# A change to a kernel

A Trainium2 kernel in raw Bass. Each change is traced through the code before it is run; then its result is given, and at the end why.

## The inputs

From the reference program:

~~~python
D_MODEL = 1024
BATCH = 1
SEQ = 512
DEPTH = 1
DEC_BATCH = 8
DEC_SEQ = 1
PAST_LEN = 1024
PAGE_SIZE = 128
D_RNN = D_MODEL
LRU_BLOCKS = 16
LRU_BW = D_RNN // LRU_BLOCKS
CONV_W = 4
LRU_C = 8.0
N_HEADS = 8
HEAD_DIM = 64
N_KV = 2
GROUP = N_HEADS // N_KV
D_Q = N_HEADS * HEAD_DIM
D_KV = N_KV * HEAD_DIM
ROPE_DIM = HEAD_DIM // 4
ROPE_THETA = 500000.0
CMP_LEN = 32
CMP_STRIDE = 16
CMP_HID = 256
SLC_BLOCK = 64
N_SEL = 16
WINDOW = 512
Q_BLOCK = 64
N_EXPERTS = 32
TOP_K = 4
D_FF = D_MODEL
SWIGLU_LIMIT = 7.0
SWIGLU_ALPHA = 1.702
EPS = 1e-6
NEG = -1e30
BIG = 1e30
kernel_name = 'hawk_nsa_moe_step'
~~~

The reference program's inputs, by name, type and shape:

~~~text
x_prompt: float32 [1, 512, 1024]
x_sample: float32 [8, 1, 1024]
page_table: int32 [8, 8]
cache_k_cmp: float32 [1, 80, 128, 2, 64]
cache_v_cmp: float32 [1, 80, 128, 2, 64]
cache_k_slc: float32 [1, 80, 128, 2, 64]
cache_v_slc: float32 [1, 80, 128, 2, 64]
cache_k_win: float32 [1, 8, 512, 2, 64]
cache_v_win: float32 [1, 8, 512, 2, 64]
state_h: float32 [1, 8, 1024]
state_conv: float32 [1, 8, 3, 1024]
g_mix: float32 [1, 1024]
w_in: float32 [1, 1024, 5400]
conv_w: float32 [1, 4, 1024]
conv_b: float32 [1, 1024]
lru_wa: float32 [1, 16, 64, 64]
lru_ba: float32 [1, 16, 64]
lru_wx: float32 [1, 16, 64, 64]
lru_bx: float32 [1, 16, 64]
lru_lambda: float32 [1, 1024]
g_q: float32 [1, 64]
g_k_cmp: float32 [1, 64]
g_k_slc: float32 [1, 64]
g_k_win: float32 [1, 64]
cmp_pos_k: float32 [1, 32, 64]
cmp_w1_k: float32 [1, 32, 64, 256]
cmp_w2_k: float32 [1, 256, 64]
cmp_pos_v: float32 [1, 32, 64]
cmp_w1_v: float32 [1, 32, 64, 256]
cmp_w2_v: float32 [1, 256, 64]
w_proj_a: float32 [1, 1024, 1024]
w_proj_b: float32 [1, 512, 1024]
w_out: float32 [1, 1024, 1024]
g_ffn: float32 [1, 1024]
router_w: float32 [1, 1024, 32]
router_b: float32 [1, 32]
exp_w_up: float32 [1, 32, 1024, 2048]
exp_b_up: float32 [1, 32, 2048]
exp_w_down: float32 [1, 32, 1024, 1024]
exp_b_down: float32 [1, 32, 1024]
~~~

## The kernel

This version passes the check below. Parts that the changes do not touch are left out, as marked.

~~~python
from contextlib import ExitStack
import math
import numpy as np
import concourse.bass as bass
from concourse import mybir
ALU = mybir.AluOpType
ACT = mybir.ActivationFunctionType
AX = mybir.AxisListType.X
F32 = mybir.dt.float32
I32 = mybir.dt.int32
U32 = mybir.dt.uint32
F32R = mybir.dt.float32r
P = 128
D = 1024
KD = D // P
NPR = 512
NSA = 8
NT = NPR + NSA
HN = NT // 2
QT_N = NPR // P
TT = QT_N + 1
PAST = 1024
PAGE = 128
NPG = PAST // PAGE
NPAGES = NSA * NPG
HD = 64
NKV = 2
NG = 4
NH = NKV * NG
NROW = NSA * NH
NHN = NH + 3 * NKV
QC = NH * HD
KVC = 6 * NKV * HD
TC = QC + KVC + 3 * NH
LP = 8
NCH = 32
CHS = PAST // 16
CF = 256
WIN = 512
# ... lines 40 to 51 left out
NSLOT = 6
ROUTER_IN = 80
VC = 3 * NKV * HD
# ... lines 55 to 71 left out
def build(nc, d):
    ctx = ExitStack()
    with ctx:
# ... lines 75 to 83 left out
        slab, slab_r = both("slab", KD * TC)
        xn_st, xn_r = both("xn", KD * NT)
        xn = xn_st[:, :].rearrange("p (k t) -> p k t", k=KD)
        wide, wide_r = both("wide", TT * (QC + KVC + 3 * NH))
        qraw = wide[:, 0:TT * QC].rearrange("p (t c) -> p t c", t=TT)
        kvraw = wide[:, TT * QC:].rearrange("p (t c) -> p t c", t=TT)
        qT = sb("qT", [P, NG, NT])
        kT = sb("kT", [P, 3, NT])
        oT_st = sb("oT", [P, NG * NT])
        oT = oT_st[:, :].rearrange("p (g t) -> p g t", g=NG)
        ident = sb("ident", [P, P])
        SMALL = 1670
        small = sb("small", [P, SMALL])
        bank = ctx.enter_context(nc.psum_tensor("bank", [P, 8, 512], F32))
# ... lines 98 to 113 left out
        selv = part(2)
        rmat = part(NROW)
        emat = part(NROW)
# ... lines 117 to 120 left out
        pagetab = part(NPAGES)
# ... lines 122 to 127 left out
        stat = part(32)
# ... lines 129 to 133 left out
        slot_of, count_of, order_of, j = {}, {}, {}, 0
        loads = [0] * NSLOT
        for name, n in ring_plan():
            slot_of[name], order_of[name] = j % NSLOT, j
            assert j % NSLOT + n <= NSLOT
            if n == 1 and name != "vwin":
                loads[j % NSLOT] += 1
                count_of[name] = 16 * loads[j % NSLOT]
# ... lines 142 to 145 left out
        def chunk(name, n=1):
            s = slot_of[name]
            return ring[:, s * SLOT:(s + n) * SLOT]
        def w8(name):
            return chunk(name).rearrange("p (k n) -> p k n", k=KD)
        xsq = ring[:, 4 * SLOT:4 * SLOT + KD * NT].rearrange("p (k t) -> p k t", k=KD)
        rstd = ring[:, 4 * SLOT + KD * NT:4 * SLOT + KD * NT + NT]
        wtok = slab[:, :].rearrange("p (k n) -> p k n", k=KD)
        A = slab[:, 0:4 * NT].rearrange("p (m t) -> p m t", m=4)
        V = slab[:, 4 * NT:8 * NT].rearrange("p (m t) -> p m t", m=4)
        IX = slab[:, 8 * NT:12 * NT].rearrange("p (m t) -> p m t", m=4)
        Y = slab[:, 12 * NT:20 * NT].rearrange("p (m t) -> p m t", m=KD)
        gh = slab[:, 0:4096].rearrange("p (v f h c) -> p v f h c", v=2, f=2, h=2)
        p1c = slab[:, 4096:5120].rearrange("p (b c) -> p b c", b=2)
        hrep = slab[:, 5120:5632].rearrange("p (f h r c) -> p f h r c", f=2, h=2, r=4)
        ghp = slab[:, 5632:6144].rearrange("p (v f c) -> p v f c", v=2, f=2)[:, :, :, 0:64]
        ckT = slab[:, 4096:4608]
# ... lines 163 to 169 stand in the diff
        gain = oT_st[:, NHN * HD:2 * NHN * HD].rearrange("p (h c) -> p h c", h=NHN)
        bd = oT_st[:, 0:2 * KD * P].rearrange("p (x m c) -> p x m c", x=2, m=KD)
        qf = qraw[:, :, :].rearrange("p t c -> p (t c)")
        xpp = qf[:, 0:2 * 515].rearrange("p (b c) -> p b c", b=2)
        xc = qf[:, 1030:1030 + 2 * NT].rearrange("p (b c) -> p b c", b=2)
        xp = qf[:, 0:LP * 66 * 2].rearrange("p (v l c) -> p v l c", v=2, l=LP)
        w2 = qf[:, 1056:1056 + 2 * 2 * 3 * HD].rearrange("p (v f c) -> p v f c", v=2, f=2)
        ckTp = qf[:, 2016:2048]
        cvp = qf[:, 2048:2560].rearrange("p (v g e) -> p v g e", v=2, g=4)
# ... lines 179 to 184 stand in the diff
        sg = slab[:, 4160:4160 + 2 * NT].rearrange("p (b t) -> p b t", b=2)
        mb = slab[:, 5200:5200 + NT]
        sq_rows = oT_st[:, 0:D]
        xm = slab[:, 5120:5120 + 3 * D].rearrange("p (b n) -> p b n", b=3)
        tn = slab[:, 8288:8288 + 2048].rearrange("p (b n) -> p b n", b=2)
        kvf = kvraw[:, :, :].rearrange("p t c -> p (t c)")
# ... lines 191 to 197 left out
        gffn = qf[:, 0:D]
        bdn = qf[0:NE, D:2 * D]
        rw = oT_st[:, 0:0]
        qtf = qT[:, :, :].rearrange("p g t -> p (g t)")
# ... lines 202 to 218 left out
        GX = [slab[:, b * D:(b + 1) * D] for b in (0, 1)]
        XT = [slab[:, (2 + b) * D:(3 + b) * D].rearrange("p (k t) -> p k t", k=KD) for b in (0, 1)]
        HH, HL = [slab_r[:, (4 + b) * D:(5 + b) * D].rearrange("p (k t) -> p k t", k=KD) for b in (0, 1)]
        HHf = slab_r[:, 4 * D:5 * D].bitcast(F32)
        YR = [slab[:, (6 + b) * D:(7 + b) * D] for b in (0, 1)]
        AA = [slab[:, 8192 + b * 512:8704 + b * 512] for b in (0, 1)]
        UU = [slab[:, 9216 + b * 512:9728 + b * 512] for b in (0, 1)]
# ... lines 226 to 231 left out
        S = {n: sem(n) for n in """
# ... lines 233 to 236 left out
            xsk_in xsv_in xsv_in_pool kslc_in vslc_in w2_in
            cs_done p1_copied gh_raw xp_ready vt_done cp_done pp_copied ghp_raw gh_gelu hrep_ready ck_done ck_copied ck_act
            att_s att_max att_p att_pc att_ce att_cs att_ta att_pa att_pv att_o rec_free vwin_in
            smp_pe smp_dve smp_act smp_max smask_in bias_ready u_ready ua_ready
# ... lines 241 to 246 left out
        y0_out = [sem(f"y0_out{b}") for b in range(3)]
        x_in, wtok_in = ([sem(f"{n}{c}") for c in range(4)] for n in ("x_in", "wtok_in"))
        ring_in = [sem(f"ring_in{i}") for i in range(NSLOT)]
        block = ctx.enter_context(nc.Block())
# ... lines 251 to 261 stand in the diff
            return ring[:, eslot[c] * SLOT:(eslot[c] + 1) * SLOT]
        def expert_slot_low(c):
            return ring_r[:, eslot[c] * SLOT:(eslot[c] + 1) * SLOT]
        def split(x):
            return x.rearrange("p (h t) -> p h t", h=2)
        def fraction(k):
            return P if k < QT_N else NSA
        frees = {"ar0": (S["ar_done"], 4), "ag0": (S["ag_done"], 4), "ar1": (S["ar_done"], 8), "ag1": (S["ag_done"], 8),
                 "xsk": (S["cs_done"], 4), "w1k": (S["cp_done"], 2), "xsv": (S["cs_done"], 8), "w1v": (S["cp_done"], 4),
                 "kslc": (S["smp_pe"], 2), "vslc": (S["smp_pe"], 9), "kwin": (S["smp_pe"], 3), "vwin": (S["smp_pe"], 7),
# ... lines 272 to 275 left out
        before = {}
# ... lines 277 to 283 left out
        def some_pages(eng, dst, pool, signal, first, n):
            with eng.Fori(first // 4, (first + n) // 4) as i:
                rows = [eng.value_load(pagetab[0:1, bass.ds(4 * i + u, 1)].bitcast(I32), min_val=0, max_val=d["n_phys"] - 1)
                        for u in range(4)]
                for u, page in enumerate(rows):
                    eng.dma_start(dst[:, bass.ds((4 * i + u) * P, P)], pool[bass.ds(page * P, P), :]).then_inc(signal, 16)
        @block.sync
        def _(sp):
# ... lines 292 to 298 left out
            def load(name, src):
                slots_free(name)
                sp.dma_start(chunk(name)[:, 0:src.shape[1]], src).then_inc(ring_in[slot_of[name]], 16)
            def load_pages(name, pool, signal, pages=NPAGES):
                slots_free(name)
                some_pages(sp, chunk(name, 2), pool, signal, 0, pages)
# ... lines 305 to 317 left out
            sp.dma_start(chunk("kwin").rearrange("p (n k) -> p n k", n=NSA), d["k_win"])\
                .then_inc(ring_in[slot_of["kwin"]], 16)
# ... lines 320 to 334 left out
            def expert_chunk(e, c):
                dst = ring[:, eslot[c] * SLOT:(eslot[c] + 1) * SLOT]
                if c < 4:
                    q = order[c]
                    src = d["w_up"][bass.ds(e * D, D), q * 512:(q + 1) * 512].rearrange("(k p) n -> p k n", p=P)
                    dst = dst.rearrange("p (k n) -> p k n", k=KD)
                else:
                    src = d["w_down"][bass.ds(e * D + (c - 4) * 512, 512), :].rearrange("(f p) n -> p f n", p=P)
                    dst = dst.rearrange("p (f n) -> p f n", f=4)
                sp.dma_start(dst, src).then_inc(ring_in[eslot[c]], 16)
# ... lines 345 to 360 left out
        def _(pe):
            mm = pe.matmul
# ... lines 363 to 411 left out
            for m in range(KD):
                for name, pair, done, freed in (("ar", 0, "ar_done", "ar_copied"), ("ag", 1, "ag_done", "ag_gelu")):
                    name += str(m // 4)
                    if m % 4 == 0:
                        pe.wait_ge(ring_in[slot_of[name]], count_of[name])
# ... lines 417 to 429 left out
            def hidden_samples(v):
                xs = chunk(("xsk", "xsv")[v], 2).rearrange("p (g l c) -> p g l c", g=NPAGES, l=2 * LP)
                w1 = chunk(("w1k", "w1v")[v]).rearrange("p (x l f) -> p x l f", x=2, l=LP)
                if v == 0:
                    pe.wait_ge(S["xsk_in"], 16 * NPAGES)
                else:
                    pe.wait_ge(S["xsv_in"], 8 * NPAGES)
                    pe.wait_ge(S["xsv_in_pool"], 8 * NPAGES)
                name = ("w1k", "w1v")[v]
                pe.wait_ge(ring_in[slot_of[name]], count_of[name])
# ... lines 440 to 464 left out
            for t in range(QT_N):
                r = pe.transpose(bank[:, 7, t * P:(t + 1) * P], kvraw[:, t, VC:VC + P], ident[:, :])
# ... lines 467 to 475 left out
            for x in range(4):
                f, h = divmod(x, 2)
                a, b = pads[h]
                mm(bank[:, 0, :], w2[:, 0, f, a:b], gh[:, 0, f, h, :], start=x == 0, stop=x == 3)
            for x in range(4):
                f, h = divmod(x, 2)
                a, b = pads[h]
                r = mm(bank[:, 1, 0:32], w2[:, 0, f, a:b], ghp[:, 0, f, h * 32:(h + 1) * 32], start=x == 0, stop=x == 3)
            r.then_inc(S["ck_done"], 1)
            pe.wait_ge(S["gh_gelu"], 4)
            for t in range(4):
                for h in range(2):
                    for f in range(2):
                        mm(bank[:, 2, t * P + h * HD:t * P + (h + 1) * HD], gh[:, 1, f, h, t * P:(t + 1) * P],
                           w2[:, 1, f, HD:2 * HD], start=f == 0, stop=f == 1)
            pe.wait_ge(S["hrep_ready"], 1)
            for h in range(2):
                for f in range(2):
                    r = mm(bank[:, 3, h * HD:(h + 1) * HD], hrep[:, f, h, :, :].rearrange("p r c -> p (r c)"),
                           w2[:, 1, f, HD:2 * HD], start=f == 0, stop=f == 1)
            r.then_inc(S["ck_done"], 1)
            def scores(i):
                kind, qt, b, g = items[i]
                if kind == "out":
                    return
                if i >= 2 and items[i - 2][0] == "full":
                    pe.wait_ge(S["att_p"], n_full[i - 2])
                elif i >= 2 and items[i - 2][0] == "cmp":
                    pe.wait_ge(S["att_pc"], n_cmp[i - 2])
                s0 = 2 * (i % 2)
                q = slice(qt * P, (qt + 1) * P)
                for kv in range(NKV):
                    r0 = slice(HD * kv, HD * (kv + 1))
                    if kind == "cmp":
                        for gg in range(NG):
                            r = mm(bank[:, s0 + kv, gg * 32:gg * 32 + 32], qT[r0, gg, q], ckTp[r0, :], start=True, stop=True)
                    else:
                        r = mm(bank[:, s0 + kv, 0:(qt + 1) * P], qT[r0, g, q], kT[r0, b, 0:(qt + 1) * P],
                               start=True, stop=True)
                r.then_inc(S["att_s"], 1)
# ... lines 516 to 522 stand in the diff
                    pe.wait_ge(S["att_pc"], n_cmp[i])
                if i >= 1:
# ... lines 525 to 531 stand in the diff
                        r = pe.transpose(bank[:, 4, kv * P:(kv + 1) * P], PR[:, i % 2, 0, kv * P:(kv + 1) * P], ident[:, :])
                else:
                    for kv in range(NKV):
                        for t in range(qt + 1):
                            r = pe.transpose(bank[:, 4 + kv, t * P:(t + 1) * P], PR[:, i % 2, kv, t * P:(t + 1) * P],
                                             ident[:, :])
                r.then_inc(S["att_pa"], 1)
            def values(i):
                kind, qt, b, g = items[i]
                if kind == "out":
                    return
                pe.wait_ge(S["att_ta"], i + 1)
                if n_v[i] >= 3:
                    pe.wait_ge(S["att_o"], n_v[i] - 2)
                o = 6 + n_v[i] % 2
                if kind == "cmp":
                    for kv in range(NKV):
                        r = mm(bank[:, o, kv * 256:(kv + 1) * 256], PT[:, i % 2, 0, kv * P:(kv + 1) * P],
                               cvp[:, kv, :, :].rearrange("p g e -> p (g e)"), start=True, stop=True)
                else:
                    for kv in range(NKV):
                        for t in range(qt + 1):
                            c = VC + b * P + kv * HD
# ... lines 555 to 612 stand in the diff
                    pe.wait_ge(S["vwin_in"], 16 * NSA)
                else:
# ... lines 615 to 621 stand in the diff
                c = slice((m % 4) * P, (m % 4 + 1) * P)
                for x, (name, done, ks) in enumerate((("ga", "ga_done", KD), ("pa", "pa_done", KD),
                                                      ("gb", "gb_done", KD), ("pb", "pb_done", NG))):
                    name += str(m // 4)
                    if m % 4 == 0:
                        pe.wait_ge(ring_in[slot_of[name]], count_of[name])
                    if m >= 1:
                        if x % 2 == 0:
                            pe.wait_ge(S["sg_ready"], 2 * m - 1 + x // 2)
                        else:
# ... lines 632 to 637 stand in the diff
                        r = two_halves(x, w[:, k, c], src[:, k, :], k == 0, k == ks - 1)
# ... lines 639 to 645 stand in the diff
                for h in range(2):
                    w = w8(f"wo{h}")
                    if t == 0:
                        pe.wait_ge(ring_in[slot_of[f"wo{h}"]], count_of[f"wo{h}"])
                    for k in range(KD):
                        r = mm(bank[0:RN, 6 * (t % 2) + h, :], mT[:, k, t * RN:(t + 1) * RN], w[:, k, :],
                               start=k == 0, stop=k == KD - 1)
                r.then_inc(S["wo_done"], 1)
            def places(t):
# ... lines 655 to 657 left out
                for u in range(t + 1):
                    lhs = tri if u == t else onesm[:, 0:RN]
                    r = mm(bank[0:RN, 5, P:P + NE], lhs[0:RN, :], m4[0:RN, u, :], start=u == 0, stop=u == t)
                if t == RT - 1:
                    for u in range(RT):
                        r = mm(bank[0:RN, 5, P + NE:P + 2 * NE], onesm[0:RN, 0:RN], m4[0:RN, u, :],
                               start=u == 0, stop=u == RT - 1)
                r.then_inc(S["pos_done"], 1)
            def route_rows(t):
# ... lines 667 to 669 left out
                for k in range(KD):
                    r = pe.transpose(bank[:, 2 + k // 4, (k % 4) * P:(k % 4) * P + RN], tn[0:RN, t % 2, k * P:(k + 1) * P],
                                     ident[0:RN, 0:RN])
# ... lines 673 to 676 left out
                for k in range(KD):
                    r = mm(bank[0:RN, 4, t * NE:(t + 1) * NE], tT[:, k, 0:RN], rwt[:, k, :], start=k == 0, stop=k == KD - 1)
                r.then_inc(S["lg_done"], 1)
            def down_biases(t):
# ... lines 681 to 684 left out
                pe.transpose(bank[0:NE, 5, 0:RN], gd[0:RN, :], ident[0:RN, 0:RN]).then_inc(S["gd_turned"], 1)
# ... lines 686 to 688 left out
                for h in range(2):
                    r = mm(bank[0:RN, 2 + h, :], gdT[0:NE, 0:RN], bdn[:, h * 512:(h + 1) * 512], start=True, stop=True)
# ... lines 691 to 709 left out
            def block_of(n, par, following):
                for c in range(4):
                    pe.wait_ge(ring_in[eslot[c]], 16 * n + 16 + ebase[c])
# ... lines 713 to 754 left out
        def _(act):
# ... lines 756 to 771 left out
            for t in range(TT):
# ... lines 773 to 777 left out
                fn(kvraw[0:m, t, 512:792], bank[0:m, b + 2, 0:280], ACT.Copy).then_inc(S["tok_copied"], 1)
# ... lines 779 to 804 left out
            for m in range(KD):
# ... lines 806 to 810 left out
                fn(xps[:, m, :, 3], bank[:, 1, NPR - HN:HN], ACT.Copy).then_inc(S["ar_copied"], 1)
# ... lines 812 to 849 left out
            for t in range(TT):
                m = fraction(t)
                r = fn(kvraw[0:m, t, KVC:KVC + 24], kvraw[0:m, t, KVC:KVC + 24], ACT.Tanh, scale=0.5)
            r.then_inc(S["gates_t"], 1)
            def exponentials(i):
                kind, qt, b, g = items[i]
                if kind == "out":
                    return
                if i >= 2:
                    act.wait_ge(S["att_pa"], i - 1)
# ... lines 860 to 864 left out
                n = (qt + 1) * P
                for kv in range(NKV):
                    r = fn(PR[:, i % 2, kv, 0:n], bank[:, 2 * (i % 2) + kv, 0:n], ACT.Exp, scale=SCALE,
                           bias=stat[:, 4 * (i % 2) + kv:4 * (i % 2) + kv + 1],
                           accum_out=stat[:, 4 * (i % 2) + 2 + kv:4 * (i % 2) + 3 + kv])
                r.then_inc(S["att_p"], 1)
            def turned(i):
                kind, qt, b, g = items[i]
                act.wait_ge(S["att_pa"], i + 1)
                if kind == "out":
                    fn(oT[:, :, qt * P:(qt + 1) * P], bank[:, 4, :].rearrange("p (g t) -> p g t", g=NG), ACT.Copy)\
                        .then_inc(S["att_ta"], 1)
                    return
                if i >= 2:
                    act.wait_ge(S["att_pv"], n_v[i - 2])
                if kind == "cmp":
                    fn(PT[:, i % 2, 0, 0:256], bank[:, 4, 0:256], ACT.Copy).then_inc(S["att_ta"], 1)
                else:
                    n = (qt + 1) * P
                    fn(PT[:, i % 2, :, 0:n], bank[:, 4:6, 0:n], ACT.Copy).then_inc(S["att_ta"], 1)
            act.wait_ge(S["ck_done"], 2)
            fn(ckT[:, :], bank[:, 0, :], ACT.Copy)
            fn(cv[:, :, :], bank[:, 2, :].rearrange("p (t c) -> p t c", t=4), ACT.Copy).then_inc(S["ck_act"], 1)
            act.wait_ge(S["ck_copied"], 2 * NG)
            exponentials(0)
            for i in range(len(items)):
                turned(i)
                if i + 1 < len(items):
                    exponentials(i + 1)
            R = slice(0, NROW)
            act.wait_ge(S["smp_max"], 1)
            fn(sw[R, 0:512], sw[R, 0:512], ACT.Exp, scale=SCALE, bias=stat[R, 8:9], accum_out=stat[R, 9:10])\
                .then_inc(S["smp_act"], 1)
            for b in (2, 1):
                act.wait_ge(S["smp_max"], 4 - b)
                fn(stat[R, 12:13], stat[R, 11:12], ACT.Exp, scale=SCALE, bias=stat[R, 8:9])
# ... lines 901 to 907 stand in the diff
                    act.wait_ge(S[done], m + 1)
                    if m >= 1:
                        act.wait_ge(S["m_ready"], m)
                    fn(split(sg[:, x, :]), halves(2 * x), ACT.Tanh, scale=0.5).then_inc(S["sg_ready"], 1)
# ... lines 912 to 938 left out
            def block_of(n, par, following):
                for hf in range(2):
                    act.wait_ge(S["up_read"], 4 * n + 2 * hf + 5)
                    fn(SG[hf], AA[hf], ACT.Sigmoid, scale=ALPHA).then_inc(S["sig_ready"], 1)
                    if hf == 0:
                        act.wait_ge(ring_in[eslot[4]], 16 * n + 16 + ebase[4])
# ... lines 945 to 948 left out
                    if hf == 0:
                        act.wait_ge(ring_in[eslot[5]], 16 * n + 16 + ebase[5])
# ... lines 951 to 970 left out
        def _(dve):
            v = nc.vector
            mine = Steps(dve, S["dve_steps"])
            def one(ins, sem=None):
                mine(ins, sem)
                mine.settle()
# ... lines 977 to 1087 left out
            def prompt_rows(vv):
                src = kT[:, 0, 0:NPR] if vv == 0 else bank[:, 7, :]
                src = src.rearrange("p (c l two) -> p two l c", c=NCH, l=LP)
# ... lines 1091 to 1118 left out
            for f in range(2):
                for h in range(2):
                    src = ghp[:, 1, f, h * 32:(h + 1) * 32].rearrange("p (o c) -> p o c", o=1).to_broadcast([P, 4, 32])
# ... lines 1122 to 1135 left out
            def maxima(i):
                kind, qt, b, g = items[i]
                if kind == "out":
                    return
                dve.wait_ge(S["att_s"], n_v[i])
                if kind == "cmp":
                    if i >= 2:
                        dve.wait_ge(S["att_pa"], i - 1)
                    x = PR[:, i % 2, 0, 0:256].rearrange("p (h c) -> p h c", h=NH)
                    vis = negc[:, qt, :].rearrange("p (o c) -> p o c", o=1).to_broadcast([P, NG, 32])
                    for kv in range(NKV):
                        s = bank[:, 2 * (i % 2) + kv, 0:P].rearrange("p (h c) -> p h c", h=NG)
                        one(v.tensor_tensor(x[:, kv * NG:(kv + 1) * NG, :], s, vis, ALU.add))
                    one(v.tensor_reduce(stat[:, 16:24], x, AX, ALU.max))
                    mx = stat[:, 16:24].rearrange("p (h o) -> p h o", o=1).to_broadcast([P, NH, 32])
# ... lines 1151 to 1153 left out
                diag = s[:, :, qt * P:(qt + 1) * P]
                one(v.tensor_tensor(diag, diag, causal.rearrange("p (o c) -> p o c", o=1).to_broadcast([P, 2, P]), ALU.add))
                st = 4 * (i % 2)
                one(v.tensor_reduce(stat[:, 24:26], s[:, :, 0:(qt + 1) * P], AX, ALU.max))
                if i >= 2 and items[i - 2][0] == "full":
                    dve.wait_ge(S["att_p"], n_full[i - 2])
                one(v.tensor_scalar(stat[:, st:st + 2], stat[:, 24:26], -SCALE, None, ALU.mult), S["att_max"])
            def weights(i):
                kind, qt, b, g = items[i]
                if kind == "cmp":
                    dve.wait_ge(S["att_cs"], n_cmp[i])
                    x = PR[:, i % 2, 0, 0:256].rearrange("p (h c) -> p h c", h=NH)
                    one(v.tensor_tensor(x, x, cmask[:, qt, :].rearrange("p (o c) -> p o c", o=1).to_broadcast([P, NH, 32]), ALU.mult))
                    one(v.tensor_reduce(stat[:, 16:24], x, AX, ALU.add))
                    one(v.tensor_scalar(stat[:, 16:24], stat[:, 16:24], 1e-30, None, ALU.max))
                    one(v.reciprocal(stat[:, 16:24], stat[:, 16:24]))
                    gt = kvraw[:, qt, KVC:KVC + NH].rearrange("p (g v) -> p v g", g=NG)
                    w = stat[:, 16:24].rearrange("p (v g) -> p v g", v=NKV)
                    one(v.tensor_tensor(w, w, gt, ALU.mult))
                    one(v.tensor_tensor(x, x, stat[:, 16:24].rearrange("p (h o) -> p h o", o=1).to_broadcast([P, NH, 32]), ALU.mult),
                        S["att_pc"])
                elif kind == "full":
# ... lines 1176 to 1178 left out
                    c = KVC + b * NH + g * NKV
                    w = stat[:, 26 + 2 * (i % 2):28 + 2 * (i % 2)]
                    one(v.tensor_tensor(w, w, kvraw[:, qt, c:c + NKV], ALU.mult))
            def outputs(i):
                kind, qt, b, g = items[i]
                if kind == "out":
                    return
# ... lines 1186 to 1202 stand in the diff
                    maxima(i + 1)
                if items[i][0] != "cmp":
                    weights(i)
                if i >= 1:
                    outputs(i - 1)
# ... lines 1208 to 1222 stand in the diff
                                selh[R, :].rearrange("p (o h) -> p o h", o=1).to_broadcast([NROW, 3, NH]), ALU.mult))
            one(v.tensor_reduce(stat[R, 0:3], aux.rearrange("p (b h) -> p b h", b=3), AX, ALU.add))
            one(v.tensor_tensor(aux[:, 0:16].rearrange("p (b n) -> p b n", b=2), bank[R, 1, 0:16].rearrange("p (b n) -> p b n", b=2),
                                sel8[R, :].rearrange("p (o n) -> p o n", o=1).to_broadcast([NROW, 2, NSA]), ALU.mult))
            one(v.tensor_reduce(stat[R, 3:5], aux[:, 0:16].rearrange("p (b n) -> p b n", b=2), AX, ALU.add))
            vn = qf[R, 1600:1728].rearrange("p (b e) -> p b e", b=2)
            for b in range(2):
                x = bank[R, 1, 256 + b * P:256 + (b + 1) * P]
                one(v.tensor_scalar(vn[:, b, :], x[:, 0:HD], selv[R, 0:1], None, ALU.mult))
                one(v.scalar_tensor_tensor(vn[:, b, :], x[:, HD:P], selv[R, 1:2], vn[:, b, :], ALU.mult, ALU.add))
            dve.wait_ge(S["smask_in"], 16)
            one(v.tensor_tensor(sw[R, 0:512], bank[R, 0, :], smask[R, :], ALU.add))
            one(v.tensor_reduce(stat[R, 10:11], sw[R, 0:512], AX, ALU.max))
            one(v.tensor_scalar(stat[R, 8:9], stat[R, 10:11], -SCALE, None, ALU.mult), S["smp_max"])
            dve.wait_ge(S["smp_act"], 1)
            one(v.reciprocal(stat[R, 13:14], stat[R, 9:10]))
            one(v.tensor_scalar(sw[R, 0:512], sw[R, 0:512], stat[R, 13:14], None, ALU.mult))
            one(v.tensor_reduce(sw[R, 512:576], sw[R, 0:512].rearrange("p (n c) -> p c n", n=NSA), AX, ALU.add), S["smp_dve"])
            def branch_max(b):
# ... lines 1242 to 1253 stand in the diff
                    dve.wait_ge(S["smp_pe"], 4)
                    one(v.memset(sw[R, 0:1], 0.0))
                one(v.tensor_scalar(stat[R, 8:9], stat[R, 10:11], -SCALE, None, ALU.mult), S["smp_max"])
            def branch_turned(b, tiles):
                dve.wait_ge(S["smp_act"], 3 - b)
                w, wn = stat[R, 17 + b:18 + b], stat[R, 19 + b:20 + b]
                one(v.tensor_tensor(w, stat[R, 9:10], stat[R, 12:13], ALU.add))
                one(v.reciprocal(w, w))
# ... lines 1262 to 1272 stand in the diff
                one(v.scalar_tensor_tensor(oS[R, :], sw2o[R, :], stat[R, 17 + b:18 + b], oS[R, :], ALU.mult, ALU.add), S["smp_dve"])
# ... lines 1274 to 1287 stand in the diff
            one(v.tensor_tensor(cand, four[:, 1:15], pg.rearrange("p (j i) -> p j i", i=4)[:, 0:14, 3], ALU.add))
            one(v.tensor_reduce(stat[R, 14:15], cand, AX, ALU.min))
            one(v.tensor_scalar(cand, cand, stat[R, 14:15], None, ALU.is_le))
            one(v.tensor_tensor(cand, cand, iota16[R, 1:15], ALU.mult))
            one(v.tensor_reduce(stat[R, 14:15], cand, AX, ALU.max))
            one(v.tensor_scalar(four, iota16[R, :], stat[R, 14:15], NEG, ALU.is_equal, ALU.mult))
            branch_max(0)
            branch_turned(0, NPG)
            branch_out(1)
            branch_out(0)
# ... lines 1298 to 1304 stand in the diff
                dve.wait_ge(S["pa_done"], m + 1)
                one(v.scalar_tensor_tensor(split(mT[:, m, :]), split(sg[:, 0, :]), 1.0, halves(1), ALU.add, ALU.mult))
                dve.wait_ge(S["sg_ready"], 2 * m + 2)
                dve.wait_ge(S["pb_done"], m + 1)
                one(v.scalar_tensor_tensor(split(mb), split(sg[:, 1, :]), 1.0, halves(3), ALU.add, ALU.mult))
                one(v.tensor_tensor(mT[:, m, :], mT[:, m, :], mb, ALU.add), S["m_ready"])
            N = slice(0, RN)
# ... lines 1312 to 1329 left out
            def choose(t):
# ... lines 1331 to 1340 left out
                one(v.tensor_reduce(m4[N, t, :], ohall[N, t, :, :].rearrange("p k e -> p e k"), AX, ALU.add), S["m4_ready"])
# ... lines 1342 to 1421 left out
        def _(pool):
            dma = pool.dma_start
            dma(ident[:, :], d["ident"]).then_inc(S["ident_in"], 16)
# ... lines 1425 to 1428 left out
            for t in range(TT):
                m = fraction(t)
                dma(d["o_kv"][t * P:t * P + m, :], kvraw[0:m, t, 0:KVC]).then_inc(S["kv_out"], 16)
            dma(d["o_vwin"][:, WIN - 1, :], kvraw[0:NSA, QT_N, VC + 2 * P:VC + 3 * P]).then_inc(S["kv_out"], 16)
# ... lines 1433 to 1435 left out
            dma(d["o_kwin"][:, :, 0:WIN - 1], d["k_win"][:, :, 1:WIN]).then_inc(S["outs_done"], 16)
            dma(d["o_vwin"][:, 0:WIN - 1, :], d["v_win"][:, 1:WIN, :]).then_inc(S["outs_done"], 16)
            pool.wait_ge(S["qk_dve"], TT)
            dma(d["o_kwin"][:, :, WIN - 1], kT[:, 2, NPR:NT], allow_slow_non_contiguous=True).then_inc(S["outs_done"], 16)
# ... lines 1440 to 1448 left out
            pool.wait_ge(S["ck_copied"], 2 * NG)
            dma(smask[0:NROW, :], d["smask"]).then_inc(S["smask_in"], 16)
            pool.wait_ge(S["smp_dve"], 8)
# ... lines 1452 to 1552 left out
def _layouts(x):
# ... lines 1554 to 1565 left out
    kv = [w[:, o + i * P:o + (i + 1) * P] for i in range(6)]
# ... lines 1567 to 1629 left out
def kernel(**inputs):
# ... lines 1631 to 1640 left out
    kv = o["o_kv"].reshape(NT, 6, NKV, HD)
# ... lines 1642 to 1646 left out
    kwin = o["o_kwin"].reshape(NKV, HD, NSA, WIN).transpose(2, 3, 0, 1)
# ... lines 1648 to 1653 left out
~~~

## The check

Each version is built for the chip and then run in the instruction-level simulator with its race detector on. The run must end, and the outputs must be finite and agree with the reference within bounds. A version can fail by a data race, a semaphore race, a deadlock, NaN or inf, wrong values, a read of memory that it has not written, or a refusal by the build. The simulator fills memory that was never written with NaN and refuses most reads of bytes that still belong to an earlier tile.

## Change 1, to the kernel above

~~~diff
--- before.py
+++ after.py
@@ -163,7 +163,6 @@
         cv = slab[:, 4608:5120].rearrange("p (t c) -> p t c", t=4)
         PR = slab[:, 0:2048].rearrange("p (b h k) -> p b h k", b=2, h=2)
         PT = slab[:, 2048:4096].rearrange("p (b h k) -> p b h k", b=2, h=2)
-        OA = slab[:, 5120:5632].rearrange("p (g v e) -> p g v e", g=NG, v=NKV)
         qbd = slab[:, 5632:5696]
         qz = slab[:, 5696:6208]
         sqt = oT_st[:, 0:NHN * HD].rearrange("p (h c) -> p h c", h=NHN)
@@ -179,6 +178,7 @@
         smask = qf[:, 0:512]
         oS = qf[:, 512:576]
         sw = qf[:, 576:576 + 1024]
+        OA = [x.rearrange("p (g v e) -> p g v e", g=NG, v=NKV) for x in (slab[:, 5120:5632], qf[:, 576:1088])]
         sw2 = slab[:, 0:1024]
         sw2o = slab[:, 1024:1088]
         mT = slab[:, 0:KD * NT].rearrange("p (k t) -> p k t", k=KD)
@@ -251,11 +251,13 @@
         items = []
         for qt in range(QT_N):
             items.append(("cmp", qt, 0, 0))
-            items += [("full", qt, b, g) for b in (1, 2) for g in range(NG)]
-            items.append(("out", qt, 0, 0))
+            full = [("full", qt, b, g) for b in (1, 2) for g in range(NG)]
+            items += full[0:1] + ([("out", qt - 1, 0, 0)] if qt else []) + full[1:]
+        items.append(("out", QT_N - 1, 0, 0))
         n_full = [sum(x[0] == "full" for x in items[:i + 1]) for i in range(len(items))]
         n_cmp = [sum(x[0] == "cmp" for x in items[:i + 1]) for i in range(len(items))]
         n_v = [a + b for a, b in zip(n_full, n_cmp)]
+        turned_at = {x[1]: i for i, x in enumerate(items) if x[0] == "out"}
         def halves(pair, n=HN):
             return bank[:, 2 * pair:2 * pair + 2, 0:n]
         def expert_slot(c):
@@ -516,7 +518,7 @@
             def turn(i):
                 kind, qt, b, g = items[i]
                 if kind == "out":
-                    pe.wait_ge(S["att_o"], n_v[i])
+                    pe.wait_ge(S["att_o"], (1 + 2 * NG) * (qt + 1))
                 elif kind == "full":
                     pe.wait_ge(S["att_p"], n_full[i])
                 else:
@@ -525,7 +527,7 @@
                     pe.wait_ge(S["att_ta"], i)
                 if kind == "out":
                     for gg in range(NG):
-                        r = pe.transpose(bank[:, 4, gg * P:(gg + 1) * P], OA[:, gg, :, :].rearrange("p v e -> p (v e)"),
+                        r = pe.transpose(bank[:, 4, gg * P:(gg + 1) * P], OA[qt % 2][:, gg, :, :].rearrange("p v e -> p (v e)"),
                                          ident[:, :])
                 elif kind == "cmp":
                     for kv in range(NKV):
@@ -555,58 +557,60 @@
                             r = mm(bank[:, o, kv * HD:(kv + 1) * HD], PT[:, i % 2, kv, t * P:(t + 1) * P],
                                    kvraw[:, t, c:c + HD], start=t == 0, stop=t == qt)
                 r.then_inc(S["att_pv"], 1)
+            R = slice(0, NROW)
+            def sample_scores():
+                pe.wait_ge(S["smp_dve"], 1)
+                mm(bank[R, 0, :], qbd[:, :], ckT[:, :], start=True, stop=True)
+                for b in (0, 1):
+                    mm(bank[R, 1, b * NSA:(b + 1) * NSA], qbd[:, :], kT[:, 1 + b, NPR:NT], start=True, stop=True)
+                for b in range(3):
+                    if b:
+                        mm(bank[R, 1, 128 + b * P:128 + (b + 1) * P], emat[0:NSA, :], kvraw[0:NSA, QT_N, VC + b * P:VC + (b + 1) * P],
+                           start=True, stop=True)
+                mm(bank[R, 1, 32:32 + 24], emat[0:NSA, :], kvraw[0:NSA, QT_N, KVC:KVC + 24], start=True, stop=True)\
+                    .then_inc(S["smp_pe"], 1)
+                kslc = chunk("kslc", 2)
+                pe.wait_ge(S["kslc_in"], 16 * NPAGES)
+                for h in range(2):
+                    for n in range(NSA):
+                        r = mm(bank[R, 2 + h, :], qz[:, n * NROW:(n + 1) * NROW], kslc[:, n * PAST + h * 512:n * PAST + (h + 1) * 512],
+                               start=n == 0, stop=n == NSA - 1)
+                r.then_inc(S["smp_pe"], 1)
+                pe.wait_ge(ring_in[slot_of["kwin"]], count_of["kwin"])
+                kwin = chunk("kwin")
+                for n in range(NSA):
+                    r = mm(bank[R, 5, :], qz[:, n * NROW:(n + 1) * NROW], kwin[:, n * WIN:(n + 1) * WIN],
+                           start=n == 0, stop=n == NSA - 1)
+                r.then_inc(S["smp_pe"], 1)
             pe.wait_ge(S["ck_copied"], 2 * NG)
             pe.wait_ge(S["ck_act"], 1)
             scores(0)
             for i in range(len(items)):
                 if i + 1 < len(items):
                     scores(i + 1)
-                if items[i][0] == "out":
+                if i == len(items) - 1:
                     values(i - 1)
+                    sample_scores()
                     turn(i)
                 else:
                     turn(i)
                     if i >= 1:
                         values(i - 1)
-            R = slice(0, NROW)
-            pe.wait_ge(S["smp_dve"], 1)
             pe.wait_ge(S["att_ta"], len(items))
-            mm(bank[R, 0, :], qbd[:, :], ckT[:, :], start=True, stop=True)
-            for b in (0, 1):
-                mm(bank[R, 1, b * NSA:(b + 1) * NSA], qbd[:, :], kT[:, 1 + b, NPR:NT], start=True, stop=True)
-            for b in range(3):
-                if b:
-                    mm(bank[R, 1, 128 + b * P:128 + (b + 1) * P], emat[0:NSA, :], kvraw[0:NSA, QT_N, VC + b * P:VC + (b + 1) * P],
-                       start=True, stop=True)
-            mm(bank[R, 1, 32:32 + 24], emat[0:NSA, :], kvraw[0:NSA, QT_N, KVC:KVC + 24], start=True, stop=True)\
-                .then_inc(S["smp_pe"], 1)
-            kslc = chunk("kslc", 2)
-            pe.wait_ge(S["kslc_in"], 16 * NPAGES)
-            for h in range(2):
-                for n in range(NSA):
-                    r = mm(bank[R, 5 + h, :], qz[:, n * NROW:(n + 1) * NROW], kslc[:, n * PAST + h * 512:n * PAST + (h + 1) * 512],
-                           start=n == 0, stop=n == NSA - 1)
-            r.then_inc(S["smp_pe"], 1)
-            pe.wait_ge(ring_in[slot_of["kwin"]], count_of["kwin"])
-            kwin = chunk("kwin")
-            for n in range(NSA):
-                r = mm(bank[R, 7, :], qz[:, n * NROW:(n + 1) * NROW], kwin[:, n * WIN:(n + 1) * WIN],
-                       start=n == 0, stop=n == NSA - 1)
-            r.then_inc(S["smp_pe"], 1)
             pe.wait_ge(S["smp_dve"], 2)
             for t in range(4):
-                pe.transpose(bank[:, 2, t * NROW:(t + 1) * NROW], sw[R, t * P:(t + 1) * P], ident[R, R])
-            mm(bank[R, 3, 0:64], rmat[R, :], sw[R, 512:576], start=True, stop=True).then_inc(S["smp_pe"], 1)
+                pe.transpose(bank[:, 6, t * NROW:(t + 1) * NROW], sw[R, t * P:(t + 1) * P], ident[R, R])
+            mm(bank[R, 4, 0:64], rmat[R, :], sw[R, 512:576], start=True, stop=True).then_inc(S["smp_pe"], 1)
             pe.wait_ge(S["smp_dve"], 3)
             for t in range(4):
-                r = mm(bank[R, 4, 0:P], PT[:, 0, 0, t * NROW:(t + 1) * NROW], cv[:, t, :], start=t == 0, stop=t == 3)
+                r = mm(bank[R, 7, 0:P], PT[:, 0, 0, t * NROW:(t + 1) * NROW], cv[:, t, :], start=t == 0, stop=t == 3)
             r.then_inc(S["smp_pe"], 1)
             vslc = chunk("vslc", 2).rearrange("p (g c) -> p g c", g=NPAGES)
             vwin = chunk("vwin").rearrange("p (g c) -> p g c", g=NSA * 4)
             for b, (tiles, vals) in enumerate(((4, vwin), (NPG, vslc))):
                 pe.wait_ge(S["smp_act"], 2 + b)
                 for t in range(tiles):
-                    r = pe.transpose(bank[:, 2, t * NROW:(t + 1) * NROW], sw[R, t * P:(t + 1) * P], ident[R, R])
+                    r = pe.transpose(bank[:, 6, t * NROW:(t + 1) * NROW], sw[R, t * P:(t + 1) * P], ident[R, R])
                 r.then_inc(S["smp_pe"], 1)
                 pe.wait_ge(S["smp_dve"], 4 + b)
                 if b == 0:
@@ -615,7 +619,7 @@
                     pe.wait_ge(S["vslc_in"], 16 * NPAGES)
                 for n in range(NSA):
                     for t in range(tiles):
-                        r = mm(bank[R, 3 + 3 * b + n // 4, (n % 4) * P:(n % 4 + 1) * P], PT[:, 0, 0:2, :].rearrange("p a k -> p (a k)")[:, t * NROW:(t + 1) * NROW],
+                        r = mm(bank[R, 2 * b + n // 4, (n % 4) * P:(n % 4 + 1) * P], PT[:, 0, 0:2, :].rearrange("p a k -> p (a k)")[:, t * NROW:(t + 1) * NROW],
                                vals[:, n * tiles + t, :], start=t == 0, stop=t == tiles - 1)
                 r.then_inc(S["smp_pe"], 1)
             for m in range(KD):
@@ -632,6 +636,8 @@
                             pe.wait_ge(S["m_ready"], m)
                     if m == 0 and x == 3:
                         pe.wait_ge(S["smp_dve"], 8)
+                    elif m == 0 and x == 0:
+                        pe.wait_ge(S["smp_dve"], 6)
                     w = chunk(name)[:, 0:ks * 512].rearrange("p (k n) -> p k n", k=ks)
                     src = {"pa": Y, "pb": oT}.get(name[:2], xn)
                     for k in range(ks):
@@ -639,7 +645,7 @@
                     r.then_inc(S[done], 1)
                     if m == 0 and x == 0:
                         pe.wait_ge(S["smp_dve"], 7)
-                        pe.transpose(bank[0:HD, 6, 0:NROW], oS[R, :], ident[R, R]).then_inc(S["smp_pe"], 1)
+                        pe.transpose(bank[0:HD, 7, 0:NROW], oS[R, :], ident[R, R]).then_inc(S["smp_pe"], 1)
             def out_rows(t):
                 if t >= 2:
                     pe.wait_ge(S["xm_ready"], t - 1)
@@ -901,7 +907,7 @@
                 if b == 1:
                     src, out = sw[R, :], sw[R, :]
                 else:
-                    src, out = bank[R, 7, 1:WIN], sw[R, 1:WIN]
+                    src, out = bank[R, 5, 1:WIN], sw[R, 1:WIN]
                 fn(out, src, ACT.Exp, scale=SCALE, bias=stat[R, 8:9], accum_out=stat[R, 9:10]).then_inc(S["smp_act"], 1)
             for m in range(KD):
                 for x, done in ((0, "ga_done"), (1, "gb_done")):
@@ -1186,17 +1192,28 @@
                 dve.wait_ge(S["att_pv"], n_v[i])
                 o = 6 + n_v[i] % 2
                 if kind == "cmp":
-                    if i:
-                        dve.wait_ge(S["att_pa"], i)
-                    one(v.tensor_copy(OA[:, :, :, :].rearrange("p g v e -> p v g e"),
+                    if qt >= 2:
+                        dve.wait_ge(S["att_pa"], turned_at[qt - 2] + 1)
+                    one(v.tensor_copy(OA[qt % 2][:, :, :, :].rearrange("p g v e -> p v g e"),
                                       bank[:, o, :].rearrange("p (v g e) -> p v g e", v=NKV, g=NG)), S["att_o"])
                     return
                 for kv in range(NKV):
                     w = stat[:, 26 + 2 * (i % 2) + kv:27 + 2 * (i % 2) + kv]
-                    one(v.scalar_tensor_tensor(OA[:, g, kv, :], bank[:, o, kv * HD:(kv + 1) * HD], w, OA[:, g, kv, :],
+                    one(v.scalar_tensor_tensor(OA[qt % 2][:, g, kv, :], bank[:, o, kv * HD:(kv + 1) * HD], w, OA[qt % 2][:, g, kv, :],
                                                ALU.mult, ALU.add), S["att_o"] if kv else None)
+            def sample_queries():
+                one(v.memset(qbd[:, :], 0.0))
+                one(v.memset(qz[:, :], 0.0))
+                for kv in range(NKV):
+                    r0 = slice(kv * HD, (kv + 1) * HD)
+                    one(v.tensor_copy(qbd[r0, :].rearrange("p (n g v) -> p v g n", n=NSA, g=NG)[:, kv, :, :], qT[r0, :, NPR:NT]))
+                for n in range(NSA):
+                    one(v.tensor_copy(qz[:, n * (NROW + NH):n * (NROW + NH) + NH], qbd[:, n * NH:(n + 1) * NH]),
+                        S["smp_dve"] if n == NSA - 1 else None)
             maxima(0)
             for i in range(len(items)):
+                if i == len(items) - 4:
+                    sample_queries()
                 if items[i][0] == "cmp":
                     weights(i)
                 if i + 1 < len(items):
@@ -1208,15 +1225,6 @@
             R = slice(0, NROW)
             def sel(x, m, w):
                 return x.rearrange("p (a o) -> p a o", o=1).to_broadcast([NROW, m, w])
-            dve.wait_ge(S["att_ta"], len(items))
-            one(v.memset(qbd[:, :], 0.0))
-            one(v.memset(qz[:, :], 0.0))
-            for kv in range(NKV):
-                r0 = slice(kv * HD, (kv + 1) * HD)
-                one(v.tensor_copy(qbd[r0, :].rearrange("p (n g v) -> p v g n", n=NSA, g=NG)[:, kv, :, :], qT[r0, :, NPR:NT]))
-            for n in range(NSA):
-                one(v.tensor_copy(qz[:, n * (NROW + NH):n * (NROW + NH) + NH], qbd[:, n * NH:(n + 1) * NH]),
-                    S["smp_dve"] if n == NSA - 1 else None)
             dve.wait_ge(S["smp_pe"], 1)
             aux = sw[R, 576:576 + 24]
             one(v.tensor_tensor(aux.rearrange("p (b h) -> p b h", b=3), bank[R, 1, 32:56].rearrange("p (b h) -> p b h", b=3),
@@ -1242,12 +1250,12 @@
                 if b == 0:
                     dve.wait_ge(S["smp_pe"], 6)
                     one(v.tensor_tensor(sw[R, :].rearrange("p (h j k) -> p h j k", h=2, j=8),
-                                        bank[R, 5:7, :].rearrange("p h (j k) -> p h j k", j=8),
+                                        bank[R, 2:4, :].rearrange("p h (j k) -> p h j k", j=8),
                                         four.rearrange("p (h j o) -> p h j o", h=2, o=1).to_broadcast([NROW, 2, 8, 64]), ALU.add))
                     one(v.tensor_reduce(stat[R, 10:11], sw[R, :], AX, ALU.max))
                 else:
                     dve.wait_ge(S["smp_pe"], 3)
-                    one(v.tensor_reduce(stat[R, 10:11], bank[R, 7, 1:WIN], AX, ALU.max))
+                    one(v.tensor_reduce(stat[R, 10:11], bank[R, 5, 1:WIN], AX, ALU.max))
                 one(v.tensor_tensor(stat[R, 10:11], stat[R, 10:11], stat[R, 3 + b:4 + b], ALU.max))
                 one(v.tensor_copy(stat[R, 11:12], stat[R, 3 + b:4 + b]))
                 if b:
@@ -1262,11 +1270,11 @@
                 one(v.tensor_tensor(w, w, stat[R, 1 + b:2 + b], ALU.mult))
                 one(v.tensor_tensor(wn, w, stat[R, 12:13], ALU.mult))
                 dve.wait_ge(S["smp_pe"], 8 - 2 * b)
-                one(v.tensor_copy(pt[:, 0:tiles * NROW], bank[:, 2, 0:tiles * NROW]), S["smp_dve"])
+                one(v.tensor_copy(pt[:, 0:tiles * NROW], bank[:, 6, 0:tiles * NROW]), S["smp_dve"])
             def branch_out(b):
                 dve.wait_ge(S["smp_pe"], 9 - 2 * b)
                 x = sw2[R, :].rearrange("p (a e) -> p a e", e=HD)
-                one(v.tensor_tensor(x.rearrange("p (b a) e -> p b a e", b=2), bank[R, 6 - 3 * b:8 - 3 * b, :].rearrange("p b (a e) -> p b a e", e=HD),
+                one(v.tensor_tensor(x.rearrange("p (b a) e -> p b a e", b=2), bank[R, 2 - 2 * b:4 - 2 * b, :].rearrange("p b (a e) -> p b a e", e=HD),
                                     sel16[R, :].rearrange("p (b a o) -> p b a o", b=2, o=1).to_broadcast([NROW, 2, 8, HD]), ALU.mult))
                 one(v.tensor_reduce(sw2o[R, :], sw2[R, :].rearrange("p (a e) -> p e a", e=HD), AX, ALU.add))
                 one(v.scalar_tensor_tensor(oS[R, :], vn[:, b, :], stat[R, 19 + b:20 + b], oS[R, :], ALU.mult, ALU.add))
@@ -1274,14 +1282,14 @@
             branch_max(1)
             dve.wait_ge(S["smp_pe"], 4)
             pt = PT[:, 0, 0:2, :].rearrange("p a k -> p (a k)")
-            one(v.tensor_copy(pt[:, 0:256], bank[:, 2, 0:256]), S["smp_dve"])
+            one(v.tensor_copy(pt[:, 0:256], bank[:, 6, 0:256]), S["smp_dve"])
             pg = qf[R, 1728:1792]
             four = qf[R, 1792:1808]
             cand = qf[R, 1808:1822]
-            one(v.tensor_copy(pg, bank[R, 3, 0:64]))
+            one(v.tensor_copy(pg, bank[R, 4, 0:64]))
             dve.wait_ge(S["smp_pe"], 5)
-            one(v.tensor_scalar(oS[R, :], bank[R, 4, 0:HD], selv[R, 0:1], None, ALU.mult))
-            one(v.scalar_tensor_tensor(oS[R, :], bank[R, 4, HD:P], selv[R, 1:2], oS[R, :], ALU.mult, ALU.add))
+            one(v.tensor_scalar(oS[R, :], bank[R, 7, 0:HD], selv[R, 0:1], None, ALU.mult))
+            one(v.scalar_tensor_tensor(oS[R, :], bank[R, 7, HD:P], selv[R, 1:2], oS[R, :], ALU.mult, ALU.add))
             one(v.tensor_scalar(oS[R, :], oS[R, :], stat[R, 0:1], None, ALU.mult))
             branch_turned(1, 4)
             one(v.tensor_reduce(four, pg.rearrange("p (j i) -> p j i", i=4), AX, ALU.add))
@@ -1298,7 +1306,7 @@
             dve.wait_ge(S["smp_pe"], 10)
             for kv in range(NKV):
                 one(v.tensor_copy(oT[kv * HD:(kv + 1) * HD, :, NPR:NT],
-                                  bank[0:HD, 6, 0:NROW].rearrange("p (n g v) -> p v g n", n=NSA, g=NG)[:, kv, :, :]),
+                                  bank[0:HD, 7, 0:NROW].rearrange("p (n g v) -> p v g n", n=NSA, g=NG)[:, kv, :, :]),
                     S["smp_dve"] if kv else None)
             for m in range(KD):
                 dve.wait_ge(S["sg_ready"], 2 * m + 1)
~~~

### Trace

1. The diff in order.
- The `OA` alias becomes a list: `slab[:, 5120:5632]` and `qf[:, 576:1088]`.
- `items`: each "out" of a query tile moves behind the first "full" of the next tile; `turned_at` is new.
- PE `turn`: the out wait becomes `att_o >= 9*(qt+1)`, and it reads `OA[qt % 2]`.
- PE: `sample_scores` becomes a function called before the last `turn`. Its outputs go to banks 0, 1, 2, 3, 5; later sample results go to banks 4, 6, 7, then 0-3 for the branch values.
- PE gates: a new `smp_dve >= 6` wait at m=0, x=0; the oS transpose goes to bank 7.
- ACT: the window exp reads bank 5.
- DVE: `outputs` uses two OA buffers with an `att_pa` wait for qt >= 2; `sample_queries` runs at i = len-4; `dve.wait_ge(S["att_ta"], len(items))` is removed; bank numbers follow.

2. The item list. qt0: cmp 0, full 1-8. qt1: cmp 9, full 10, out0 11, full 12-18. qt2: cmp 19, full 20, out1 21, full 22-28. qt3: cmp 29, full 30, out2 31, full 32-38. Last: out3 39. The length stays 40, n_v[38] = 36, and `turned_at` = {0:11, 1:21, 2:31, 3:39}.

3. Does an early out deadlock? `turn(11)` wants `att_o >= 9`. DVE raises it to 9 in `outputs(8)`, at its trip i=9, after `att_pv >= 9`. PE runs `values(8)` at its own trip 9, after `turn(9)`. `maxima(10)` needs `att_s` 11, given by `scores(10)` at PE trip 9. Nothing there needs `turn(11)`. `values(10)` follows `turn(11)` and wants `att_o >= 9`, already met. The last trip wants 36 from `outputs(38)`, which needs `values(38)`, issued before `turn(39)`. No cycle.

4. Is a score bank reused too early when items[i-2] is "out"? `scores(13)` has no wait and writes banks 2 and 3, last used by item 9. PE already passed `att_pc >= n_cmp[9]` in `turn(9)`, so the DVE reads of item 9 are over. PR and PT: `exponentials(13)` waits `att_pa >= 12`, which covers item 9. `turned(13)` waits `att_pv >= n_v[11]`, equal to n_v[10] = 11, which covers the values of items 9 and 10. Closed.

5. Bank 4 for `turn(11)`: the wait `att_ta >= 11` means ACT has finished copying item 10. `turned(11)` waits `att_pa >= 12` before reading the bank, and `turn(12)` waits `att_ta >= 12`. Closed.

6. OA reuse. At qt=2, `outputs(19)` rewrites OA[0] after `att_pa >= turned_at[0] + 1`, which is 12, so the out0 transposes have finished. At qt=3, OA[1] waits 22. The first fill of OA[1], by `outputs(9)`, overlaps `xp` (qf 0:1056) and 32 columns of `w2` (1056:1824). Their PE reads precede `values(9)` in program order, and the Trainium skill's TensorE page states that matmuls start and complete in program order; DVE waits `att_pv >= 10`. Closed. `smask` (0:512) and `oS` (512:576) do not overlap.

7. `sample_queries` at DVE trip 36 writes slab 5632:6208. OA[0] ends at 5632, so they are disjoint; `ghp` lies there, but PE read it before the attention loop. `smp_dve` becomes 1 there, and PE waits for it at trip 39. Closed.

8. Banks of `sample_scores`. Banks 0, 1 were item 38's and 2, 3 item 37's; `turn(38)` waited `att_p` for item 38 and `turn(37)` for item 37, and each exp follows its maxima. Bank 5 was read by `turned(38)`; `values(38)` waited `att_ta >= 39`. Closed.

9. What went with the removed DVE wait on `att_ta`? Formerly no DVE sample instruction could begin before the last out had been turned and copied. Now DVE, after `outputs(38)`, meets only `dve.wait_ge(S["smp_pe"], 1)` and `dve.wait_ge(S["smask_in"], 16)` before it writes
`one(v.tensor_tensor(sw[R, 0:512], bank[R, 0, :], smask[R, :], ALU.add))`.
`sw = qf[:, 576:576 + 1024]`, so this write covers qf 576:1088 on partitions 0-63.

10. Who else holds those bytes? `OA[1]` is `qf[:, 576:1088]`, exactly the same columns. The last out is qt=3, and 3 % 2 = 1, so `turn(39)` transposes OA[1]. PE's order at trip 39 is `values(38)`, `sample_scores()`, `turn(39)`. The first `smp_pe` increment sits on the `bank[R, 1, 32:32 + 24]` matmul, near the start of `sample_scores`. After it PE still waits for `kslc_in`, issues 16 score matmuls, waits for `kwin`, issues 8 more, and only then reads OA[1].

11. Could another wait close it? `smask_in` comes from a DMA queued on Pool after `ck_copied`, with no tie to `turn(39)`. The DVE operations in between write `aux` (qf 1152:1176), stat and `vn` (qf 1600:1728) and wait on nothing from PE except `smp_pe >= 1`. The `att_ta >= len(items)` wait survives on PE only, after the transposes. `turn(39)` waits for `att_o >= 36`, which orders it after the OA fills but not against the `sw` write. So the DVE write and the PE read have no ordering either way. The likely timing even puts the DVE write first, since PE has 24 matmuls of 512 columns to do; then oT for tile 3 would be built from sample scores in half its partitions.

12. The remaining banks, briefly. `smp_dve` runs: 1 queries, 2 sw, 3 pt, 4 and 5 branch_turned, 6 branch_out(1), 7 branch_out(0), 8 oT. The window values in banks 0, 1 come after `smp_dve >= 4`, beyond the DVE reads there. The page values in banks 2, 3 come after 5, beyond `branch_max(0)`. Gate x=0 in banks 0, 1 waits 6, x=1 follows the wait for 7, and x=3 in banks 6, 7 waits 8. Bank 5's window exp is covered by `smp_act >= 2`, and bank 4 by PE's `att_ta >= 40` and the later `smp_dve` waits. These hold.

13. Weighing. The bank moves, the item order and the OA rotation all close. One fault remains, present on every schedule: DVE's write of `sw[R, 0:512]` and PE's transposes of `OA[1]` in `turn(39)` touch the same SBUF bytes without a semaphore between them. A race detector should report it before output values are compared. The forecast is a data race.

Verdict before the run: it fails with a data race (chance of passing: 4 in 100).

### Result

The version failed with a data race.

~~~text
RaceCondition: Single-core race (core 0)
READ(wide) without proper synchronization with prior op WRITE(wide) which is DVE instruction #672, but this READ is only synchronized with DVE instructions through #663.
Prior Instruction I-7289 : DVE TensorTensor wait:S[smask_in]>=16 out=[dt.float32@wide_set+576:[[6520, 64], [1, 512]]] in=[dt.float32@bank_set:[[4096, 64], [1, 512]], dt.float32@wide_set:[[6520, 64], [1, 512]]] op=AluOpType.add  update:S[dve_steps]++1
Current Instruction I-2308 :  PE Matmult wait:S[att_ta]>=39 out=[dt.float32@bank_set+2048:[[4096, 128], [1, 128]]] in=[dt.float32@ident_set:[[128, 128], [1, 128]], dt.float32@wide_set+576:[[6520, 128], [1, 128]]] start_tensor_calc=True stop_tensor_calc=True is_transpose=True tile_size=(128, 128) tile_position=(0, 0) 
~~~

## Trying a fix

Steps 9 to 11 found this fault. I-7289, DVE #672, is the write of `sw[R, 0:512]` at `wide_set+576` on 64 partitions. I-2308, waiting for `att_ta` 39, is a `turn(39)` transpose of `OA[1]` there, synchronized with DVE only through #663. The last tile needs the `slab` buffer.

~~~diff
--- before.py
+++ after.py
@@ -179,5 +179,5 @@
         oS = qf[:, 512:576]
         sw = qf[:, 576:576 + 1024]
-        OA = [x.rearrange("p (g v e) -> p g v e", g=NG, v=NKV) for x in (slab[:, 5120:5632], qf[:, 576:1088])]
+        OA = [x.rearrange("p (g v e) -> p g v e", g=NG, v=NKV) for x in (qf[:, 576:1088], slab[:, 5120:5632])]
         sw2 = slab[:, 0:1024]
         sw2o = slab[:, 1024:1088]
~~~

`turn(39)` now reads slab 5120:5632, clear of `sw`, `qbd` and `qz`. The qf buffer is last read by `turn(31)`, which precedes later `att_pv` signals that DVE waits for before writing `sw`. Its first fill moves to item 0 and overlaps `xp` and `w2`, but `att_pv >= 1` follows their PE reads and ACT's earlier work. No count changes. A left-out user of either range is the main risk, and it looks small. Chance of passing: 89 in 100.

The patched version passed the check.

The pass confirms that the patched version ends without a reported race and with outputs within bounds; it was not run on a chip. The patch cures the fault by moving the last tile's buffer away from `sw`, adds no wait and gives up no part of the change. "The last tile needs the `slab` buffer" is too strong: a DVE wait for `att_pa >= len(items)` before the `sw` write would order the two as well, by holding that write until the last transposes are done. The try's claim that the first fill at item 0 comes after every earlier use of those bytes, "ACT's earlier work" included, rests partly on left-out lines; the pass reports no race there.

## Why change 1 failed

A write of SBUF bytes by one engine and an access of the same bytes by another need a semaphore path between them; here the read must get the old data, so the path must run from PE's last read to DVE's write. The rule comes from the message, and the Trainium skill's architecture page calls unsynchronised access to one memory a real hazard. Before the change, DVE's `dve.wait_ge(S["att_ta"], len(items))` and the separate `OA` at `slab[:, 5120:5632]` protected these lines. On a chip, tile 3's `oT` could be built from sample scores (not run).

The trace in hindsight. The forecast of a data race was right. Steps 9 to 11 decided it. One clause of step 11 is wrong: `sw[R, 0:512]` covers partitions 0-63 of `OA[1]`, and the transposes turn those into 64 of tile 3's 128 columns of `oT`, on every partition, not into half of its partitions. Step 6's claim that PE's reads of `xp` precede `values(9)` rests partly on left-out lines, as does step 12 for the banks of the gates. The pass of the patched version shows no race reported in the item order and the bank moves, which the trace had closed by reasoning, nor in the two-buffer rotation of `OA`, there with the buffers swapped. The suggestion in step 11 that the DVE write probably comes first agrees with the message, which lists it as the prior instruction.

To carry over. When a change moves a consumer's start ahead of another engine's last use and deletes its wait, list every byte that the freed code writes and find what may still use those bytes, the rotating buffer of the last trip included.
